# A change to a kernel

A Trainium2 kernel in raw Bass. Each change is traced through the code before it is run; then its result is given, and at the end why.

## The inputs

From the reference program:

~~~python
D_MODEL = 1024
BATCH = 1
SEQ = 256
DEPTH = 4
N_MIXERS = 3
N_A_LAYERS = (DEPTH + 2) // 3
N_B_LAYERS = (DEPTH + 1) // 3
N_C_LAYERS = DEPTH // 3
RMS_EPS = 1e-6
CONV_W = 3
NA_HEAD_DIM = 64
NA_HEADS = D_MODEL // NA_HEAD_DIM
GRID_W = 64
NA_MAX_ROWS = 8
NA_COLS = 16
NA_QCOLS = 16
NA_SPAN = NA_QCOLS + NA_COLS
HYENA_ORDER = 2
HYENA_BANDS = 16
HYENA_EMB = 1 + 2 * HYENA_BANDS
HYENA_FILTER_HIDDEN = 64
HYENA_DECAY_TARGET = 1e-2
HYENA_FAST_DECAY = 0.3
HYENA_SLOW_DECAY = 1.5
FFN_HIDDEN = ((8 * D_MODEL + 3 * 256 - 1) // (3 * 256)) * 256
DEPTH_2 = 1
N_META = 16
CHUNK = 128
META_PAD = (-N_META) % CHUNK
RET_HEADS = 8
RET_DK = 64
RET_DV = 128
RET_QK_W = RET_HEADS * RET_DK
RET_V_W = RET_HEADS * RET_DV
MLA_HEADS = 8
MLA_Q_RANK = 384
MLA_KV_RANK = 256
MLA_NOPE = 64
MLA_ROPE = 32
MLA_DV = 64
MLA_QK = MLA_NOPE + MLA_ROPE
D_FF = ((-(-8 * D_MODEL // 3) + 255) // 256) * 256
ROPE_BASE = 10000.0
GN_EPS = 1e-5
D_IN = int(sum(SPLIT_SIZES))
def setup_inputs(seed=0):
    out = dict(first_inputs(seed))
    for name, value in second_inputs(seed + 1).items():
        if name != "x":
            out[name + "_2"] = value
    return out
def setup_inputs(seed=0):
    import zlib
    import numpy as np
    out = dict(_drawn_inputs(seed))
    spreads = {}
    factors = {'b_q_norm_g': 8.0,
     'b_k_norm_g': 8.0,
     'b_rpb': 8.0,
     'c_short_b': 7.004,
     'c_f_b1': 8.0,
     'c_f_b2': 8.0,
     'c_f_freq': 8.0,
     'norm_mix_w_2': 8.0,
     'ret_gn_w_2': 8.0,
     'mla_q_norm_w_2': 8.0,
     'mla_kv_norm_w_2': 8.0,
     'norm_ffn_w_2': 7.53}
    for name, (base, spread) in spreads.items():
        noise = np.random.default_rng([zlib.crc32(name.encode()), seed]).standard_normal(out[name].shape)
        drawn = base * np.exp(spread * noise) if base else spread * noise
        out[name] = __import__('jax').numpy.asarray(drawn.astype(out[name].dtype))
    for name, factor in factors.items():
        out[name] = (out[name] * factor).astype(out[name].dtype)
    return out
~~~

## The kernel

This version passes the check below. Parts that the changes do not touch are left out, as marked.

~~~python
import math
from contextlib import ExitStack
import numpy as np
import concourse.bass as bass
from concourse import mybir
F32 = mybir.dt.float32
F32R = mybir.dt.float32r
ALU = mybir.AluOpType
ACT = mybir.ActivationFunctionType
AXX = mybir.AxisListType.X
P = 128
D = 1024
C = D // P
SEQ, META = 256, 16
L = SEQ + META
FF = 2816
FC = FF // P
DEPTH = 4
# ... lines 19 to 24 left out
NH, HD, GW, GR = 16, 64, 64, 4
# ... lines 26 to 32 left out
def _vec_layout():
    at = 0
    for name, n in (("mix_g", DEPTH * C), ("ffn_g", DEPTH * C), ("a_conv", 2 * 3 * C), ("c_conv", 3 * 24),
                    ("c_bias", 24), ("c_skip", 2 * C), ("mix_w2", C), ("ffn_w2", C), ("final_w", C), ("gn_w", C),
                    ("q_norm", QR // P), ("kv_norm", KR // P), ("q_g", 1), ("k_g", 1), ("f_b1", 1), ("f_b2", 1),
                    ("f_freq", 1)):
        VEC[name] = at
        at += n
    return at
NVEC = _vec_layout()
CON = {}
def _con_layout():
    at = 0
    for name, n in (("ident", P), ("ones", P), ("pair_ones", P), ("colmask", GW)):
        CON[name] = at
        at += n
    return at
# ... lines 50 to 54 left out
def plan():
    out, p, t, b, at = {}, 0, 0, 0, {K8: 0, K11: 0}
    seq = []
    for layer in range(DEPTH):
        seq += [(f"in{layer}", 24, K8, 24), (f"out{layer}", 8, K8, 8), (f"up{layer}", 2 * FC, K8, 2 * FC),
                (f"down{layer}", 16, K11, 8)]
    seq += [("in_ret", 24, K8, 24), ("in_mla", 6, K8, 6), ("in_gate", 16, K8, 16), ("ret_out", 8, K8, 8),
            ("mla_out", 4, K8, 8), ("w_o", 8, K8, 8), ("up4", 2 * FC, K8, 2 * FC), ("down4", 16, K11, 8)]
    for name, n, k, tiles in seq:
        out[name] = Phase(name, n, k, p, t, b, tiles, at[k])
        p, t, at[k] = p + n, t + tiles, at[k] + n
# ... lines 66 to 79 left out
YR = {"in0": 0, "in3": C, "mrg": 2 * C}
NORMS = 2 * DEPTH + 3
# ... lines 82 to 85 left out
class Chain:
    def __init__(self, eng, sem):
        self.eng, self.sem, self.n = eng, sem, 0
    def __call__(self, ins):
        self.n = self.n + 1
        ins.then_inc(self.sem, 1)
        self.eng.wait_ge(self.sem, self.n)
def build(nc, a, out):
    ctx = ExitStack()
    def sem(name):
        return ctx.enter_context(nc.semaphore(name))
# ... lines 97 to 107 left out
    x = sb("x", [P, C, L])
    hyx = overlay("hyx", [("ab", [P, 2, 2, HC], F32), ("ut", [P, 2, HC], F32), ("am", [P, 2, HC], F32)])
    mlx = overlay("mlx", [("s", [P, 3, 3, L], F32), ("pt", [P, 2, 3, L], F32)])
    xh = sb("xh", [P, C, L], F32R)
    xl = sb("xl", [P, C, L], F32R)
# ... lines 113 to 115 left out
    sumsq = sb("sumsq", [P, L])
# ... lines 117 to 120 left out
    newton = sb("newton", [P, L])
    gate = sb("gate", [P, 2, L])
    silu = sb("silu", [P, 2, L])
    up = sb("up", [P, 2, L])
    hid = sb("hid", [P, 2, L])
    filt_hid = sb("filt_hid", [FHID, SEQ])
    bank = [ctx.enter_context(nc.psum_tensor(f"bank{i}", [P, 512], F32)) for i in range(8)]
# ... lines 128 to 131 left out
    Y = [("yh", [P, C, L], F32R), ("yl", [P, C, L], F32R)]
    cm = overlay("conv", Y + [("c", [P, C, SEQ], F32), ("cv", [P, C, SEQ], F32), ("cu", [P, 2, SEQ + 2], F32)])
    att_fixed = [("qkv", [P, 24, SEQ], F32), ("bias", [P, NH, 6, GW], F32), ("nw", [P, 2, 4, SEQ], F32),
                 ("sq", [P, 2, SEQ], F32)]
    at = overlay("att", Y + att_fixed + [("s", [P, 3, 2, SEQ], F32), ("pt", [P, 2, 2, SEQ], F32),
                                         ("vt", [P, 2, 2, P], F32), ("mx", [P, 3, 2], F32), ("sm", [P, 3, 2], F32),
                                         ("rs", [P, 3, 2], F32)])
    an = overlay("att_norm", [("ms", [P, 16, SEQ], F32), ("gap", [P, 2 * C * L - 16 * SEQ], F32)] +
                 att_fixed + [("rr", [P, 16, SEQ], F32)])
# ... lines 141 to 144 left out
    rt = overlay("ret", Y + [("t", [P, 24, L], F32), ("yc", [P, RH, L], F32), ("var", [P, RH, L], F32),
                             ("vt", [P, 3, D], F32), ("e1", [P, 2, 3, L], F32), ("e2", [P, 3, L], F32),
                             ("sd", [P, 2, 3, L], F32), ("tab", [P, NRTAB], F32),
                             ("dec", [P, 2, RH], F32), ("lg", [P, 2, RH], F32)])
    ML0 = [("retyh", [P, C, L], F32R), ("retyl", [P, C, L], F32R), ("yh", [P, 4, L], F32R), ("yl", [P, 4, L], F32R)]
    ml_early = [("c", [P, 6, L], F32), ("q", [P, 2, L], F32), ("qraw", [P, L], F32), ("k", [P, 2, L], F32),
                ("kr", [P, L], F32), ("vt", [P, 3, MH * MDV], F32), ("sq", [P, 3, L], F32), ("rr", [P, 2, L], F32),
                ("ms", [P, L], F32), ("nw", [P, L], F32), ("mx", [P, 3, 3], F32), ("sm", [P, 3, 3], F32),
# ... lines 153 to 166 left out
    mg = overlay("mrg", ML0 + [("r", [P, C, L], F32)] +
                 [("yh2", [P, C, L], F32R), ("yl2", [P, C, L], F32R)])
    def v(name, m=0):
        return vec[:, bass.ds(VEC[name] + m, 1)]
    def k_(name, n, rows=P):
        return con[0:rows, CON[name]:CON[name] + n]
    ident, ones = k_("ident", P), k_("ones", P)
    A = slice(META, L)
    B = slice(0, L)
    loaded = [sem(f"panel_loaded{i}") for i in range(RING)]
    start_loaded = sem("start_loaded")
    filt_loaded = sem("filt_loaded")
    panel_hi, panel_lo, panel_used = sem("panel_hi"), sem("panel_lo"), sem("panel_used")
    bank_free = sem("proj_bank_free")
    x_hi, x_lo = sem("x_hi"), sem("x_lo")
    sumsq_done, norm_total, root_ready, rinv_ready = (sem("sumsq_done"), sem("norm_total"), sem("root_ready"),
                                                      sem("rinv_ready"))
    gate_silu, hid_ready, hid_hi, hid_lo = sem("gate_silu"), sem("hid_ready"), sem("hid_hi"), sem("hid_lo")
    y_ready, y_hi, y_lo = sem("y_ready"), sem("y_hi"), sem("y_lo")
    dve_chain, act_chain, pool_chain = sem("dve_chain"), sem("act_chain"), sem("pool_chain")
# ... lines 187 to 193 stand in the diff
    re = {s: sem(f"ret_{s}") for s in ("loaded", "lg", "silu", "rot", "roped", "vps", "vt", "e", "d", "scores", "sd",
                                       "yps", "y", "centred", "yc", "squared", "vps2", "var", "rr")}
    ms = {s: sem(f"mla_{s}") for s in ("loaded", "squared", "sums", "rr", "normed", "krot", "kr", "vps", "vt", "pt1", "qps",
# ... lines 197 to 202 stand in the diff
    def tiles_out(ph):
        return ph.t0 + ph.tiles + 4
    @block.sync
    def _(sp):
        sp.dma_start(x[:, :, A], a["xT"]).then_inc(start_loaded, 16)
        sp.dma_start(x[:, :, 0:META], a["metaT"]).then_inc(start_loaded, 16)
        sp.dma_start(vec[:], a["vec"]).then_inc(start_loaded, 16)
        sp.dma_start(con[:], a["con"]).then_inc(start_loaded, 16)
        sp.dma_start(filt_in[:], a["filt_in"]).then_inc(filt_loaded, 16)
        sp.dma_start(filt_w2[:], a["filt_w2"]).then_inc(filt_loaded, 16)
        def panels(ph, first, n):
            src, width = (a["w8"], K8 * P) if ph.k == K8 else (a["w11"], K11 * P)
            def one(i, j):
# ... lines 216 to 235 left out
        for name in ORDER:
# ... lines 237 to 240 left out
            elif name == "in1":
                panels(ph, 0, 8)
                sp.wait_ge(panel_used, ph.p0)
                sp.dma_start(at["bias"][:], a["bias"]).then_inc(bias_loaded, 16)
# ... lines 245 to 277 left out
        for m in range(C):
            sp.wait_ge(out_ready, m + 1)
            sp.dma_start(out[:, m, :], x[:, m, A]).then_inc(stored, 16)
        sp.wait_ge(stored, 16 * C)
    @block.tensor
    def _(pe):
        def panel(ph, i, j, hi, lo, cols, ready):
# ... lines 285 to 293 left out
            for tile, ks in groups:
                ps = bank[(ph.b0 + tile) % 4][:, 0:cols.stop - cols.start]
                if ph.k == K11 and j % 2 == 0:
                    pe.wait_ge(bank_free, ph.t0 + tile + 3 + 2 * i)
                elif ph.k == K8:
                    pe.wait_ge(bank_free, ph.t0 + tile + 1 + (8 if ph.name == "mla_out" else 4) * i)
                for k in ks:
                    if ready is not None and (j == 0 or (ph.k == K11 and j == 1)):
                        pe.wait_ge(ready[0], ready[1] + k + 1)
                    wc = slice(w * P, (w + 1) * P)
                    first = k == 0
                    last = k == (FC - 1 if ph.k == K11 else len(ks) - 1)
                    pe.matmul(ps, whi[:, slot, wc], hi[:, k, cols], start=first, stop=False)
                    pe.matmul(ps, whi[:, slot, wc], lo[:, k, cols], start=False, stop=False)
                    mm = pe.matmul(ps, wlo[:, slot, wc], hi[:, k, cols], start=False, stop=last)
# ... lines 309 to 323 stand in the diff
                with pe.Fori(first, rounds) as i:
                    for j in range(4):
                        panel(ph, i, j, hi, lo, cols, ready)
            else:
                for i in range(first, rounds):
                    for j in range(4):
                        panel(ph, i, j, hi, lo, cols, ready)
            for j in range(ph.n % 4):
                panel(ph, rounds, j, hi, lo, cols, None)
        def filter_layer(layer):
            if layer == 0:
                pe.wait_ge(filt_loaded, 32)
                w, y = filt_in[:, SEQ:SEQ + FHID], filt_in[:, 0:SEQ]
# ... lines 337 to 340 left out
        def attention_in(norm):
            ph = PH["in1"]
            def head_sums(i, j, m):
                pe.wait_ge(na["squared"], m + 1)
# ... lines 345 to 348 left out
                pe.matmul(bank[4 + j % 2][:, 0:SEQ], k_("pair_ones", P), at["sq"][:, j % 2, :], start=True,
                          stop=True).then_inc(na["sums"], 1)
            for j in range(4):
                panel(ph, 0, j, xh, xl, A, (x_lo, C * norm))
                if j == 0:
                    total(norm, A)
                if j >= 2:
                    head_sums(None, j - 2, j - 2)
            with pe.Fori(1, 4) as i:
                for j in range(4):
                    panel(ph, i, j, xh, xl, A, None)
                    head_sums(i, (j + 2) % 4, 4 * i + j - 2)
            for j in range(4):
                panel(ph, 4, j, xh, xl, A, None)
                if j < 2:
                    head_sums(4, j, 14 + j)
            for j in range(4):
                panel(ph, 5, j, xh, xl, A, None)
        def attention():
            ph = PH["in1"]
            pe.wait_ge(bank_free, tiles_out(ph))
            for t in range(NH + 5):
                if t % 2 == 0 and 2 <= t < NH + 2:
                    c = t // 2 - 1
                    if c:
                        pe.wait_ge(na["vt"], c)
                    for r in range(2):
                        mm = pe.transpose(bank[1][:, r * P:(r + 1) * P], at["qkv"][:, 16 + c, r * P:(r + 1) * P], ident)
                    mm.then_inc(na["vps"], 1)
# ... lines 378 to 384 stand in the diff
                    for r in range(2):
                        mm = pe.matmul(bank[4 + n % 2][:, r * SEQ:(r + 1) * SEQ],
                                       at["qkv"][rows, n // 2, r * P:(r + 1) * P],
                                       at["qkv"][rows, 8 + n // 2, :], start=True, stop=True)
                    mm.then_inc(na["scores"], 1)
                n = t - 2
                if 0 <= n < NH:
                    pe.wait_ge(na["p"], n + 1)
                    if n >= 2:
                        pe.wait_ge(na["pt"], n - 1)
                    for kt in range(2):
                        for r in range(2):
                            mm = pe.transpose(bank[6 + n % 2][:, kt * SEQ + r * P:kt * SEQ + (r + 1) * P],
                                              at["s"][:, n % 3, r, kt * P:(kt + 1) * P], ident)
                    mm.then_inc(na["turned"], 1)
                n = t - 4
                if 0 <= n < NH:
                    c = n // 2
                    pe.wait_ge(na["pt"], n + 1)
                    pe.wait_ge(na["vt"], c + 1)
                    if c >= 2:
                        pe.wait_ge(y_lo, YBASE["in1"] + c - 1)
                    rows = slice(HD * (n % 2), HD * (n % 2) + HD)
                    for kt in range(2):
                        mm = pe.matmul(bank[2 + c % 2][rows, 0:SEQ], at["vt"][:, c % 2, kt, rows],
                                       at["pt"][:, n % 2, kt, :], start=kt == 0, stop=kt == 1)
                    mm.then_inc(na["out"], 1)
            pe.wait_ge(y_lo, YBASE["in1"] + C)
        def hyena(norm):
# ... lines 414 to 425 left out
            def filter_sums(n):
# ... lines 427 to 429 left out
                for j in range(HJ):
                    for r in range(2):
                        mm = pe.matmul(sum_bank(n)[:, j:j + 1], magnitudes(n)[:, r, j * P:(j + 1) * P], ones[:, 0:1],
# ... lines 433 to 444 left out
            for j in range(4):
                panel(ph, 0, j, xh, xl, A, (x_lo, C * norm))
                if j == 0:
                    total(norm, A)
            with pe.Fori(1, 4) as i:
                for j in range(4):
                    panel(ph, i, j, xh, xl, A, None)
            pe.wait_ge(hs["tables"], 32)
            filters(0)
            for j in range(4):
                panel(ph, 4, j, xh, xl, A, None)
            for j, rows in enumerate(((), (0, 1, 2), (3, 4), ())):
                panel(ph, 5, j, xh, xl, A, None)
# ... lines 458 to 462 left out
            for n in range(4):
# ... lines 464 to 476 left out
                for i, f in enumerate((0, 2, 1, 3)):
# ... lines 478 to 493 left out
            pe.wait_ge(y_lo, YBASE["in2"] + C)
        def retention():
# ... lines 496 to 499 left out
            for i in range(8):
# ... lines 501 to 503 left out
                if i >= 2:
                    pe.wait_ge(re["vt"], i - 1)
                for r, (t0, tn) in enumerate(JT):
                    mm = pe.transpose(bank[6 + i % 2][0:tn, r * P:(r + 1) * P], rt["t"][:, 8 + i, t0:t0 + tn], ident)
                mm.then_inc(re["vps"], 1)
            pe.wait_ge(re["roped"], 8)
            pe.wait_ge(re["vt"], 8)
            for t in range(RH + 6):
                h = t
                if h < RH:
                    rows = slice(RDK * (h % 2), RDK * (h % 2) + RDK)
                    if h:
                        pe.wait_ge(re["sd"], h)
                    for r, (t0, tn) in enumerate(JT):
                        mm = pe.matmul(bank[r][0:tn, B], rt["t"][rows, 4 + h // 2, t0:t0 + tn],
                                       rt["t"][rows, h // 2, :], start=True, stop=True)
                    mm.then_inc(re["scores"], 1)
                h = t - 5
                if 0 <= h < RH:
                    pe.wait_ge(re["squared"], h + 1)
                    if h >= 2:
                        pe.wait_ge(re["var"], h - 1)
                    pe.matmul(bank[6 + h % 2][:, B], ones, gate[:, h % 2, :], start=True,
# ... lines 527 to 535 left out
                if 0 <= h < RH:
# ... lines 537 to 539 left out
                    for r, (t0, tn) in enumerate(JT):
                        mm = pe.matmul(bank[3 + h % 2][:, B], rt["vt"][0:tn, r, h * P:(h + 1) * P],
# ... lines 542 to 544 left out
        def latent():
# ... lines 546 to 549 left out
            def squares_sum(g, cn):
                pe.wait_ge(ms["squared"], g + 1)
                for i in range(cn):
                    mm = pe.matmul(bank[4 + g][:, B], ones, ml["sq"][:, i, :], start=i == 0, stop=i == cn - 1)
                mm.then_inc(ms["sums"], 1)
# ... lines 555 to 567 left out
            for r, (t0, tn) in enumerate(JT):
# ... lines 569 to 571 left out
                mm.then_inc(ms["vps"], 1)
            pe.wait_ge(bank_free, tiles_out(PH["in_gate"]))
            pe.wait_ge(ms["vt"], 3)
            for t in range(MH + 4):
# ... lines 576 to 593 left out
                if 0 <= h < MH:
# ... lines 595 to 598 left out
                    rows = slice(MDV * (h % 2), MDV * (h % 2) + MDV)
                    for r, (t0, tn) in enumerate(JT):
                        mm = pe.matmul(bank[2][rows, B], ml["vt"][0:tn, r, h * MDV:(h + 1) * MDV],
# ... lines 602 to 604 left out
                if 0 <= h < MH:
# ... lines 606 to 609 left out
                    for r, (t0, tn) in enumerate(JT):
                        mm = pe.matmul(bank[3 + r][0:tn, B], ml["q"][0:MQK, h % 2, t0:t0 + tn],
                                       ml["k"][0:MQK, h % 2, :], start=True, stop=True)
                    mm.then_inc(ms["scores"], 1)
                h = t - 3
                if 0 <= h < MH:
                    pe.wait_ge(ms["p"], h + 1)
                    for r, (t0, tn) in enumerate(JT):
                        if r == 2:
                            pe.wait_ge(ms["pt0"], h + 1)
                        elif h:
                            pe.wait_ge(ms[("pt", "pt1")[r]], h)
                        for q, (q0, qn) in enumerate(JT):
                            mm = pe.transpose(bank[6 + r % 2][0:tn, q0:q0 + qn], ml["s"][0:qn, h % 3, q, t0:t0 + tn],
                                              k_("ident", P)[0:qn, 0:qn])
                        mm.then_inc(ms["turned"], 1)
# ... lines 626 to 631 stand in the diff
                attention_in(norm)
                attention()
            elif kind == "hyena":
                hyena(norm)
            else:
                product(f"in{layer}", xh, xl, A, (x_lo, C * norm), norm)
            if layer == 0:
                filter_layer(1)
            norm += 1
            bufs = {"conv": cm, "attention": at, "hyena": hy}[kind]
            product(f"out{layer}", bufs["yh"], bufs["yl"], A, (y_lo, YBASE[f"in{layer}"]))
            product(f"up{layer}", xh, xl, A, (x_lo, C * norm), norm)
            norm += 1
            product(f"down{layer}", ffn["hh"], ffn["hl"], A, (hid_lo, FC * layer))
        product("in_ret", xh, xl, B, (x_lo, C * norm), norm)
        norm += 1
        retention()
        product("in_mla", xh, xl, B, None)
        latent()
        product("ret_out", rt["yh"], rt["yl"], B, None)
        product("mla_out", ml["yh"], ml["yl"], B, None)
        product("w_o", mg["yh2"], mg["yl2"], B, (y_lo, YBASE["mrg"]))
# ... lines 654 to 660 stand in the diff
        crossing = first + n == ph.n and ph.next_k != ph.k
        rounds = n // 4 - (1 if crossing else 0)
        def one(i, j, split):
            step(i, j, split)
        if rounds > 1:
            start = chain.n if chain else 0
            with eng.Fori(0, rounds) as i:
                if chain:
                    chain.n = start + i * per
                for j in range(4):
                    one(i, j, ph.k)
            if chain:
                chain.n = start + rounds * per
# ... lines 674 to 683 left out
    def _(act):
        link = Chain(act, act_chain)
# ... lines 686 to 692 left out
        def norm_root(norm, cols):
            act.wait_ge(norm_total, norm + 1)
# ... lines 695 to 700 left out
        def conv_tap(name, m):
            base = VEC["c_conv"] if name == "in2" else VEC["a_conv"] + (int(name[2:]) // 3) * 3 * C
            return vec[:, bass.ds(base + m, 1)]
        def first_taps(ph, first, n):
            def step(i, j, k):
# ... lines 706 to 710 left out
                else:
                    act.wait_ge(conv_in, TAPS[ph.name] - (24 if ph.name == "in3" else 0) + j + 1 + 4 * i)
                    src, dst, bias = cm["cu"][:, j % 2, 0:SEQ], cm["cv"][:, m, :], 0.0
# ... lines 714 to 716 left out
        def gates(ph, ffn_index, cols):
            w = slice(0, cols.stop - cols.start)
# ... lines 719 to 729 left out
        def y_high(ph, first, n, dst, cols, ready0):
            w = slice(0, cols.stop - cols.start)
# ... lines 732 to 736 left out
        def attention():
            ph = PH["in1"]
            def squares(i, j, k):
# ... lines 740 to 742 left out
                if not (isinstance(i, int) and m < 2):
                    act.wait_ge(na["sums"], m - 1)
                    nc.scalar.activation(an["ms"][:, m - 2, :], bank[4 + j % 2][:, 0:SEQ], ACT.Identity,
                                         bias=eps[:, 0:1], scale=1.0 / HD).then_inc(na["ms"], 1)
                nc.scalar.activation(at["sq"][:, j % 2, :], at["qkv"][:, m, :], ACT.Square).then_inc(na["squared"], 1)
# ... lines 748 to 753 left out
            link(nc.scalar.activation(an["rr"][:, 0:12, :], an["ms"][:, 0:12, :], ACT.Ln))
            for m in (14, 15):
                act.wait_ge(na["sums"], m + 1)
                nc.scalar.activation(an["ms"][:, m, :], bank[4 + m % 2][:, 0:SEQ], ACT.Identity,
                                     bias=eps[:, 0:1], scale=1.0 / HD).then_inc(na["ms"], 1)
            def split(j):
                split_hi(ph, 16, 0, j, K8)
            split(0)
            act.wait_ge(na["ms"], 16)
            link(nc.scalar.activation(an["rr"][:, 12:16, :], an["ms"][:, 12:16, :], ACT.Ln))
            split(1)
            for g in range(4):
                rr = an["rr"][:, 4 * g:4 * g + 4, :]
                nc.scalar.activation(rr, rr, ACT.Exp, scale=-0.5).then_inc(na["rr"], 1)
                act.wait_ge(na["rr"], g + 1)
                if g >= 2:
                    act.wait_ge(na["newton"], g - 1)
                nc.scalar.activation(an["nw"][:, g % 2], an["rr"][:, 4 * g:4 * g + 4, :], ACT.Square).then_inc(na["rr2"], 1)
# ... lines 772 to 778 stand in the diff
                    act.wait_ge(na["turned"], n + 1)
                    if n >= 2:
                        act.wait_ge(na["out"], n - 1)
                    nc.scalar.copy(at["pt"][:, n % 2].rearrange("p a b -> p (a b)"),
                                   bank[6 + n % 2][:]).then_inc(na["pt"], 1)
                if t % 2 == 0 and 2 <= t < NH + 2:
                    c = t // 2 - 1
                    act.wait_ge(na["vps"], c + 1)
                    if c >= 2:
                        act.wait_ge(na["out"], 2 * c - 2)
                    nc.scalar.copy(at["vt"][:, c % 2].rearrange("p a b -> p (a b)"),
                                   bank[1][:, 0:2 * P]).then_inc(na["vt"], 1)
                n = t
                if 0 <= n < NH:
                    act.wait_ge(na["biased"], n + 1)
                    for r in range(2):
                        e = nc.scalar.activation(at["s"][:, n % 3, r, :], at["s"][:, n % 3, r, :], ACT.Exp,
                                                 bias=at["mx"][:, n % 3, r:r + 1],
                                                 accum_out=at["sm"][:, n % 3, r:r + 1])
                    e.then_inc(na["exp"], 1)
        def hyena():
# ... lines 800 to 815 left out
            for j, rows in enumerate(((), (0, 1, 2), (3, 4), ())):
# ... lines 817 to 826 left out
        def retention():
# ... lines 828 to 831 left out
            for i in range(8):
                act.wait_ge(re["vps"], i + 1)
                nc.scalar.copy(rt["vt"][:, 0:2, i * P:(i + 1) * P],
                               bank[6 + i % 2][:, 0:2 * P].rearrange("p (a b) -> p a b", a=2))
                nc.scalar.copy(rt["vt"][0:JT[2][1], 2, i * P:(i + 1) * P],
                               bank[6 + i % 2][0:JT[2][1], 2 * P:3 * P]).then_inc(re["vt"], 1)
# ... lines 838 to 855 left out
            for t in range(RH + 6):
# ... lines 857 to 865 left out
                if 0 <= h < RH:
# ... lines 867 to 871 left out
                    nc.scalar.activation(gate[:, h % 2, :], rt["yc"][:, h, :], ACT.Square).then_inc(re["squared"], 1)
# ... lines 873 to 877 left out
            nc.scalar.activation(rt["var"][:], rt["var"][:], ACT.Exp, scale=-0.5).then_inc(re["rr"], 1)
        def latent():
# ... lines 880 to 885 left out
            for g, (c0, cn) in enumerate(groups):
                if g:
                    split_hi(ph, 0, 1, 0, K8)
                    act.wait_ge(ms["sums"], 1)
                nc.scalar.activation(ml["sq"][:, 0:cn, :], ml["c"][:, c0:c0 + cn, :],
                                     ACT.Square).then_inc(ms["squared"], 1)
            split_hi(ph, 0, 1, 1, K8)
            for g, (c0, cn) in enumerate(groups):
                act.wait_ge(ms["sums"], g + 1)
                link(nc.scalar.activation(ml["rr"][:, g, :], bank[4 + g][:, B], ACT.Ln, bias=eps[:, 0:1],
                                          scale=1.0 / (cn * P)))
            for g in range(2):
                nc.scalar.activation(ml["rr"][:, g, :], ml["rr"][:, g, :], ACT.Exp, scale=-0.5).then_inc(ms["rr"], 1)
# ... lines 899 to 901 left out
            for r, (t0, tn) in enumerate(JT):
                act.wait_ge(ms["vps"], r + 1)
                nc.scalar.copy(ml["vt"][0:tn, r, :], bank[4 + r][0:tn, :]).then_inc(ms["vt"], 1)
# ... lines 905 to 909 left out
            for t in range(MH + 3):
                h = t
                if h < MH:
# ... lines 913 to 917 left out
                    if h >= 2:
                        act.wait_ge(ms["scores"], h - 1)
# ... lines 920 to 928 left out
                if 0 <= h < MH:
                    act.wait_ge(ms["max"], h + 1)
                    if h >= 3:
                        act.wait_ge(ms["turned"], 3 * (h - 2))
                    for r, (t0, tn) in enumerate(JT):
                        e = nc.scalar.activation(ml["s"][0:tn, h % 3, r, :], bank[3 + r][0:tn, B], ACT.Exp,
                                                 bias=ml["mx"][0:tn, h % 3, r:r + 1], scale=MQK ** -0.5,
                                                 accum_out=ml["sm"][0:tn, h % 3, r:r + 1])
                    e.then_inc(ms["exp"], 1)
                h = t - 3
                if 0 <= h < MH:
                    turned(h, 2)
            act.wait_ge(bank_free, tiles_out(ph))
            for half in range(2):
# ... lines 943 to 948 stand in the diff
        for p in range(RING):
            act.wait_ge(loaded[p], 16)
            nc.scalar.copy(whi[:, p, 0:K8 * P], raw[:, p, 0:K8 * P]).then_inc(panel_hi, 1)
# ... lines 952 to 963 stand in the diff
                    filter_sine(1)
            elif kind == "attention":
                attention()
            else:
                hyena()
            only_split(PH[f"out{layer}"])
            norm_root(norm, A)
            norm += 1
            gates(PH[f"up{layer}"], layer, A)
            only_split(PH[f"down{layer}"])
        norm_root(norm, B)
        norm += 1
        only_split(PH["in_ret"])
# ... lines 977 to 992 left out
        norm_root(norm, B)
    @block.gpsimd
    def _(pool):
        link = Chain(pool, pool_chain)
        pool.wait_ge(start_loaded, 64)
        def decay_products():
            for h in range(RH):
                pool.wait_ge(re["e"], h + 1)
                e1 = rt["e1"][:, h % 2].rearrange("p a b -> p (a b)")
                nc.gpsimd.tensor_tensor(e1, e1, rt["e2"][:].rearrange("p a b -> p (a b)"),
                                        ALU.mult).then_inc(re["d"], 1)
        def mask_bias():
            pool.wait_ge(bias_loaded, 16)
# ... lines 1006 to 1015 stand in the diff
                s, base = bank_free, PH["down4"].t0 + 4
            else:
                s, base = x_hi, C * norm
            pool.wait_ge(s, base + 1)
            link(nc.gpsimd.tensor_tensor(sumsq[:, cols], x[:, 0, cols], x[:, 0, cols], ALU.mult))
            start = link.n
            with pool.Fori(1, C) as m:
                link.n = start + 2 * (m - 1)
                pool.wait_ge(s, base + 1 + m)
                link(nc.gpsimd.tensor_tensor(square[:, cols], x[:, m, cols], x[:, m, cols], ALU.mult))
                link(nc.gpsimd.tensor_tensor(sumsq[:, cols], sumsq[:, cols], square[:, cols], ALU.add))
            link.n = start + 2 * (C - 1)
            nc.gpsimd.memset(square[:, 0:2], 0.0).then_inc(sumsq_done, 1)
# ... lines 1029 to 1031 left out
    def _(dve):
        link = Chain(dve, dve_chain)
        V = nc.vector
# ... lines 1035 to 1041 left out
        def norm_inv(norm, cols):
# ... lines 1043 to 1045 left out
            link(V.tensor_tensor(newton[:, cols], rinv[:, cols], rinv[:, cols], ALU.mult))
            link(V.tensor_tensor(newton[:, cols], newton[:, cols], mean_sq[:, cols], ALU.mult))
            link(V.tensor_scalar(newton[:, cols], newton[:, cols], -0.5, 1.5, ALU.mult, ALU.add))
            V.tensor_tensor(rinv[:, cols], rinv[:, cols], newton[:, cols], ALU.mult).then_inc(rinv_ready, 1)
            dve.wait_ge(rinv_ready, norm + 1)
        def x_parts(m, gain, cols, norm):
            V.tensor_scalar(xh[:, m, cols], x[:, m, cols], gain, None, ALU.mult).then_inc(x_hi, 1)
            dve.wait_ge(x_hi, C * norm + m + 1)
# ... lines 1054 to 1056 left out
        def residual(ph, gain, cols, norm, next_cols):
            w = slice(0, cols.stop - cols.start)
            def step(i, j, k):
# ... lines 1060 to 1062 left out
                if not half or j % 2:
# ... lines 1064 to 1066 left out
                    if norm < NORMS - 1:
# ... lines 1068 to 1071 left out
        def scaled(ph, first, n, dst, keep=None):
            def step(i, j, k):
# ... lines 1074 to 1077 left out
                cols = A if d.shape[-1] == SEQ else B
# ... lines 1079 to 1085 left out
        def feed_forward(ph, index, cols):
            w = slice(0, cols.stop - cols.start)
# ... lines 1088 to 1098 left out
                    split_lo(ph, 0, i, j, k)
                    if j == 2:
                        low(i, 0)
                    return
                V.tensor_tensor(up[:, s, w], ps, rinv[:, cols], ALU.mult).then_inc(bank_free, 1)
                dve.wait_ge(bank_free, ph.t0 + j + 5 + 4 * i)
                dve.wait_ge(gate_silu, g0 + s + 1 + 2 * i)
                V.tensor_tensor(hid[:, s, w], silu[:, s, w], up[:, s, w], ALU.mult).then_inc(hid_ready, 1)
                split_lo(ph, 0, i, j, k)
                if j == 3:
                    low(i, 1)
            dve_steps(ph, 0, ph.n, step)
        def short_conv(layer):
# ... lines 1112 to 1117 stand in the diff
                w = VEC["a_conv"] + ai * 3 * C
                dve.wait_ge(panel_used, ph.p0 + 8 + j + 1 + 4 * i)
                V.tensor_tensor(up[:, j % 2, 0:SEQ], bank[(ph.b0 + j) % 4][:, 0:SEQ], rinv[:, A],
                                ALU.mult).then_inc(bank_free, 1)
                dve.wait_ge(bank_free, ph.t0 + 8 + j + 5 + 4 * i)
                V.tensor_tensor(cu[:, 1:SEQ + 1], up[:, j % 2, 0:SEQ], cm["c"][:, m, :], ALU.mult).then_inc(conv_in, 1)
                split_lo(ph, 8, i, j, k)
                dve.wait_ge(first_tap, TAPS[ph.name] + j + 1 + 4 * i)
                for t in (1, 2):
                    link(V.scalar_tensor_tensor(out=cv, in0=cu[:, t:t + SEQ], scalar=vec[:, bass.ds(w + t * C + m, 1)],
                                                in1=cv, op0=ALU.mult, op1=ALU.add))
            dve_steps(ph, 8, 8, conv_step, link, 8)
            ready0, y0 = YR[f"in{layer}"], YBASE[f"in{layer}"]
            def step(i, j, k):
                m = j + 4 * i
                dve.wait_ge(panel_used, ph.p0 + 16 + j + 1 + 4 * i)
                V.tensor_tensor(up[:, j % 2, 0:SEQ], bank[(ph.b0 + j) % 4][:, 0:SEQ], rinv[:, A],
                                ALU.mult).then_inc(bank_free, 1)
                dve.wait_ge(bank_free, ph.t0 + 16 + j + 5 + 4 * i)
                V.tensor_tensor(hid[:, j % 2, 0:SEQ], up[:, j % 2, 0:SEQ], cm["cv"][:, m, :],
# ... lines 1138 to 1140 left out
                V.tensor_tensor(cm["yl"][:, m, A], hid[:, j % 2, 0:SEQ], cm["yh"][:, m, A].bitcast(F32),
                                ALU.subtract).then_inc(y_lo, 1)
            dve_steps(ph, 16, 8, step)
        def y_from_bank(bufs, c, ps, cols, y0):
            V.tensor_copy(bufs["yh"][:, c, cols], ps).then_inc(y_hi, 1)
            dve.wait_ge(y_hi, y0 + c + 1)
            V.tensor_tensor(bufs["yl"][:, c, cols], ps, bufs["yh"][:, c, cols].bitcast(F32),
                            ALU.subtract).then_inc(y_lo, 1)
        def attention():
            ph = PH["in1"]
            dve_steps(ph, 0, 16, scaled(ph, 0, 16, lambda j, m: at["qkv"][:, m, :]))
            value = scaled(ph, 16, 8, lambda j, m: at["qkv"][:, 16 + m, :])
            value(0, 0, K8)
            value(0, 1, K8)
# ... lines 1155 to 1174 stand in the diff
                    dve.wait_ge(na["scores"], n + 1)
                    if n >= 3:
                        dve.wait_ge(na["turned"], n - 2)
                    for r in range(2):
                        b = at["bias"][:, n, 2 - 2 * r:6 - 2 * r, :].rearrange("p j k -> p (j k)")
                        e = V.scalar_tensor_tensor(out=at["s"][:, n % 3, r, :],
                                                   in0=bank[4 + n % 2][:, r * SEQ:(r + 1) * SEQ],
                                                   scalar=0.25 * HD ** -0.5, in1=b, op0=ALU.mult, op1=ALU.add)
                    link(e)
# ... lines 1184 to 1189 stand in the diff
                    link(V.reciprocal(at["rs"][:, n % 3, :], at["sm"][:, n % 3, :]))
                    for r in range(2):
                        e = V.tensor_scalar(at["s"][:, n % 3, r, :], at["s"][:, n % 3, r, :],
                                            at["rs"][:, n % 3, r:r + 1], None, ALU.mult)
                    e.then_inc(na["p"], 1)
                n = t - 5
                if 0 <= n < NH and n % 2:
                    dve.wait_ge(na["out"], n + 1)
                    y_from_bank(at, n // 2, bank[2 + n // 2 % 2][:, 0:SEQ], A, YBASE["in1"])
        def hyena():
            ph = PH["in2"]
            link(V.memset(hy["rawz"][:], 0.0))
            def conv_step(i, j, k):
# ... lines 1203 to 1205 left out
                V.tensor_tensor(rz[:, 1:SEQ + 1], bank[(ph.b0 + j) % 4][:, 0:SEQ], rinv[:, A],
# ... lines 1207 to 1221 left out
            def filters(n):
# ... lines 1223 to 1226 left out
                for part, op in enumerate((ALU.add, ALU.subtract)):
# ... lines 1228 to 1246 left out
            for n in range(4):
# ... lines 1248 to 1270 left out
                for j in range(HJ):
# ... lines 1272 to 1274 left out
                    link(V.tensor_scalar(t, z[:, cc, :], v("c_skip", order * C + cc), None, ALU.mult))
# ... lines 1276 to 1282 left out
                    if order:
                        y_from_bank(hy, cc, dst, A, YBASE["in2"])
        def retention():
# ... lines 1286 to 1298 left out
            for h in range(RH):
                dve.wait_ge(re["scores"], h + 1)
# ... lines 1301 to 1303 left out
                for r, (t0, tn) in enumerate(JT):
# ... lines 1305 to 1308 left out
        def retention_out():
# ... lines 1310 to 1314 left out
            for h in range(RH):
# ... lines 1316 to 1319 left out
                if h == 0:
                    dve.wait_ge(re["rr"], 1)
# ... lines 1322 to 1327 left out
        def latent():
# ... lines 1329 to 1332 left out
            for g, (c0, cn, gain) in enumerate(((0, QR // P, "q_norm"), (QR // P, KR // P, "kv_norm"))):
                dve.wait_ge(ms["rr"], g + 1)
                rr = ml["rr"][:, g, :]
                link(V.tensor_scalar(ml["ms"][:], bank[4 + g][:, B], 1.0 / (cn * P), EPS, ALU.mult, ALU.add))
                link(V.tensor_tensor(ml["nw"][:], rr, rr, ALU.mult))
                link(V.tensor_tensor(ml["nw"][:], ml["nw"][:], ml["ms"][:], ALU.mult))
                link(V.tensor_scalar(ml["nw"][:], ml["nw"][:], -0.5, 1.5, ALU.mult, ALU.add))
                link(V.tensor_tensor(rr, rr, ml["nw"][:], ALU.mult))
                for i in range(cn):
                    c = ml["c"][:, c0 + i, :]
                    e = V.scalar_tensor_tensor(out=c, in0=c, scalar=v(gain, i), in1=ml["rr"][:, g, :], op0=ALU.mult,
# ... lines 1344 to 1347 left out
            rope = slice(NOPE, MQK)
# ... lines 1349 to 1353 left out
            for t in range(MH + 5):
# ... lines 1355 to 1359 left out
                if 0 <= h < MH:
                    dve.wait_ge(ms["exp"], h + 1)
                    for r, tn in ((0, P), (2, JT[2][1])):
                        s = slice(0, 2) if r == 0 else slice(2, 3)
                        link(V.reciprocal(ml["rs"][0:tn, h % 3, s], ml["sm"][0:tn, h % 3, s]))
                    for r, (t0, tn) in enumerate(JT):
# ... lines 1366 to 1369 left out
                if h < MH:
                    q = ml["q"][0:MQK, h % 2, :]
                    dve.wait_ge(ms["qraw"], h + 1)
                    if h >= 2:
                        dve.wait_ge(ms["scores"], h - 1)
# ... lines 1375 to 1379 left out
                if 0 <= h < MH:
                    dve.wait_ge(ms["scores"], h + 1)
                    for r, (t0, tn) in enumerate(JT):
# ... lines 1383 to 1391 left out
        for m in range(C):
            x_parts(m, v("mix_g", m), A, 0)
            if m in (3, 5, 7):
                p = m // 2 - 1
                dve.wait_ge(panel_hi, p + 1)
                V.tensor_tensor(wlo[:, p, 0:K8 * P], raw[:, p, 0:K8 * P], whi[:, p, 0:K8 * P].bitcast(F32),
                                ALU.subtract).then_inc(panel_lo, 1)
        def filter_argument(layer):
            dve.wait_ge(filt_ps, layer + 1)
            F_, S_ = slice(0, FHID), slice(0, SEQ)
            arg, turns, r = up[F_, 0, S_], up[F_, 1, S_], filt_x[:]
            bias = v(("f_b1", "f_b2")[layer])[F_, :]
            link(V.tensor_scalar(arg, bank[6][F_, S_], bias, v("f_freq")[F_, :], ALU.add, ALU.mult))
            link(V.tensor_scalar(turns, arg, 1 / (2 * math.pi), ROUND, ALU.mult, ALU.add))
            link(V.tensor_scalar(turns, turns, -ROUND, None, ALU.add))
            link(V.scalar_tensor_tensor(out=arg, in0=turns, scalar=-TWO_PI_HI, in1=arg, op0=ALU.mult, op1=ALU.add))
            link(V.scalar_tensor_tensor(out=arg, in0=turns, scalar=-TWO_PI_LO, in1=arg, op0=ALU.mult, op1=ALU.add))
# ... lines 1409 to 1416 stand in the diff
                short_conv(layer)
                if layer == 0:
                    filter_argument(1)
            elif kind == "attention":
                attention()
            else:
                hyena()
            residual(PH[f"out{layer}"], ("ffn_g", layer * C), A, norm, A)
            norm_inv(norm, A)
            norm += 1
            feed_forward(PH[f"up{layer}"], layer, A)
            last = layer == DEPTH - 1
            residual(PH[f"down{layer}"], ("mix_w2", 0) if last else ("mix_g", (layer + 1) * C), A, norm,
                     B if last else A)
# ... lines 1431 to 1465 left out
        for m in range(C):
            V.scalar_tensor_tensor(out=x[:, m, A], in0=x[:, m, A], scalar=v("final_w", m), in1=rinv[:, A],
                                   op0=ALU.mult, op1=ALU.mult).then_inc(out_ready, 1)
    ctx.close()
def shape_constants():
# ... lines 1471 to 1473 left out
    con[:, CON["ones"]:CON["ones"] + P] = 1
# ... lines 1475 to 1479 left out
    def rope(rows, half, first):
        inv = (f(10000.0) ** (-np.arange(half, dtype=f) / f(half))).astype(f)
        ang = (np.arange(L, dtype=f)[:, None] * inv[None]).astype(f)
        cos, sin, rot = np.ones((P, L), f), np.zeros((P, L), f), np.zeros((P, P), f)
# ... lines 1484 to 1524 left out
def lay_out(w):
    cols = lambda t: t.reshape(-1, P).T
# ... lines 1527 to 1542 left out
    for layer in range(DEPTH):
        ts = tiles(mix_in[layer])
        if KINDS[layer] == "conv":
            ts = ts[8:24] + ts[0:8]
        add(ts)
        add(tiles(mix_out[layer]))
        add_ffn(w["f_w13"][layer][:, :FF], w["f_w13"][layer][:, FF:], w["f_w2"][layer])
# ... lines 1550 to 1579 left out
def kernel(**inputs):
# ... lines 1581 to 1586 left out
    out = nc.dram_tensor("out", (P, C, SEQ), F32, kind="ExternalOutput").ap()
# ... lines 1588 to 1590 left out
~~~

## The check

Each version is built for the chip and then run in the instruction-level simulator with its race detector on. The run must end, and the outputs must be finite and agree with the reference within bounds. A version can fail by a data race, a semaphore race, a deadlock, NaN or inf, wrong values, a read of memory that it has not written, or a refusal by the build. The simulator fills memory that was never written with NaN and refuses most reads of bytes that still belong to an earlier tile.

## Change 1, to the kernel above

~~~diff
--- before.py
+++ after.py
@@ -187,7 +187,7 @@
     eps_set = sem("eps_set")
     filt_ps, filt_arg, filt_sin = sem("filt_ps"), sem("filt_arg"), sem("filt_sin")
     bias_loaded, bias_masked = sem("bias_loaded"), sem("bias_masked")
-    na = {s: sem(f"na_{s}") for s in ("squared", "sums", "ms", "rr", "rr2", "newton", "vps", "vt", "qk", "scores",
+    na = {s: sem(f"na_{s}") for s in ("near_one", "squared", "sums", "ms", "rr", "rr2", "newton", "vps", "vt", "qk", "scores",
                                       "biased", "exp", "p", "turned", "pt", "out")}
     hs = {s: sem(f"hy_{s}") for s in ("tables", "filter_in", "F", "fr", "ab", "abs", "am", "norm", "inv", "Hps", "H",
                                       "turned", "ut", "U", "Y", "back", "z")}
@@ -197,6 +197,7 @@
                                        "qraw", "rot", "q", "kps", "k", "scores", "max", "exp", "p", "turned0",
                                        "turned", "pt0", "pt", "out")}
     gate_on = sem("gate_on")
+    first_squares = sem("first_squares")
     conv_in, first_tap = sem("conv_in"), sem("first_tap")
     out_ready, stored = sem("out_ready"), sem("stored")
     block = ctx.enter_context(nc.Block())
@@ -309,15 +310,21 @@
                     w += 1
             mm.then_inc(panel_used, 1)
         def total(norm, cols):
-            pe.wait_ge(sumsq_done, norm + 1)
-            pe.matmul(bank[7][:, cols], ones, sumsq[:, cols], start=True, stop=True).then_inc(norm_total, 1)
+            if norm:
+                pe.wait_ge(sumsq_done, norm)
+                mm = pe.matmul(bank[7][:, cols], ones, sumsq[:, cols], start=True, stop=True)
+            else:
+                pe.wait_ge(first_squares, 1)
+                for k in range(C):
+                    mm = pe.matmul(bank[7][:, cols], ones, cm["cv"][:, k, :], start=k == 0, stop=k == C - 1)
+            mm.then_inc(norm_total, 1)
         def product(name, hi, lo, cols, ready, norm=None):
             ph = PH[name]
             rounds, first = ph.n // 4, 0
             if norm is not None:
                 for j in range(4):
                     panel(ph, 0, j, hi, lo, cols, ready)
-                    if j == (2 if norm == 0 else 0):
+                    if j == 0 and norm:
                         total(norm, cols)
                 first = 1
             if rounds - first > 1:
@@ -378,7 +385,9 @@
                 n = t
                 if n < NH:
                     if n == 0:
-                        pe.wait_ge(na["qk"], 2)
+                        pe.wait_ge(na["qk"], 3)
+                    if n == NH // 2:
+                        pe.wait_ge(na["qk"], 4)
                     if n >= 2:
                         pe.wait_ge(na["biased"], n - 1)
                     rows = slice(HD * (n % 2), HD * (n % 2) + HD)
@@ -626,6 +635,7 @@
             pe.wait_ge(y_lo, YBASE["mla"] + 4)
         pe.wait_ge(start_loaded, 64)
         filter_layer(0)
+        total(0, A)
         norm = 0
         for layer, kind in enumerate(KINDS):
             if kind == "attention":
@@ -654,7 +664,7 @@
         product("up4", xh, xl, B, (x_lo, C * norm), norm)
         norm += 1
         product("down4", ffn["hh"], ffn["hl"], B, (hid_lo, FC * DEPTH))
-        pe.wait_ge(sumsq_done, norm + 1)
+        pe.wait_ge(sumsq_done, norm)
         pe.matmul(bank[7][:, B], ones, sumsq[:], start=True, stop=True).then_inc(norm_total, 1)
         assert norm + 1 == NORMS
     def steps(eng, ph, first, n, step, chain=None, per=0, ahead=4):
@@ -772,7 +782,7 @@
                 split(2 + g)
             split(6)
             split(7)
-            act.wait_ge(na["qk"], 2)
+            act.wait_ge(na["qk"], 4)
             for t in range(NH + 4):
                 n = t - 3
                 if 0 <= n < NH:
@@ -943,6 +953,8 @@
                 g = ml["g"][:, 8 * half:8 * half + 8, :]
                 nc.scalar.activation(g, g, ACT.Sigmoid).then_inc(gate_on, 1)
         act.wait_ge(eps_set, 1)
+        act.wait_ge(start_loaded, 64)
+        nc.scalar.activation(cm["cv"][:], x[:, :, A], ACT.Square).then_inc(first_squares, 1)
         def filter_sine(layer):
             act.wait_ge(filt_arg, layer + 1)
             nc.scalar.activation(filt_hid[:], filt_x[:], ACT.Sin).then_inc(filt_sin, 1)
@@ -952,12 +964,12 @@
         norm = 0
         for layer, kind in enumerate(KINDS):
             ph = PH[f"in{layer}"]
-            if layer == 0:
-                filter_sine(0)
             norm_root(norm, A)
             norm += 1
             if kind == "conv":
                 only_split(ph, 0, 8)
+                if layer == 0:
+                    filter_sine(0)
                 first_taps(ph, 8, 8)
                 y_high(ph, 16, 8, cm["yh"], A, YR[f"in{layer}"])
                 if layer == 0:
@@ -1006,10 +1018,16 @@
             bias = at["bias"][:].rearrange("p h j k -> p (h j) k")
             mask = k_("colmask", GW).unsqueeze(1).broadcast_to([P, NH * 6, GW])
             nc.gpsimd.tensor_tensor(bias, bias, mask, ALU.add).then_inc(bias_masked, 1)
-        for norm in range(NORMS):
+        def newton_products():
+            for g in range(4):
+                pool.wait_ge(na["rr2"], g + 1)
+                nw = an["nw"][:, g % 2]
+                nc.gpsimd.tensor_tensor(nw, nw, an["ms"][:, 4 * g:4 * g + 4, :], ALU.mult).then_inc(na["near_one"], 1)
+        for norm in range(1, NORMS):
             cols = A if norm < 2 * DEPTH else B
             if norm == 3:
                 mask_bias()
+                newton_products()
             if norm == 2 * DEPTH + 1:
                 decay_products()
             if norm == NORMS - 1:
@@ -1112,6 +1130,8 @@
             ph, ai = PH[f"in{layer}"], layer // 3
             link(V.memset(cm["cu"][:], 0.0))
             dve_steps(ph, 0, 8, scaled(ph, 0, 8, lambda j, m: cm["c"][:, m, :]))
+            if layer == 0:
+                filter_argument(0)
             def conv_step(i, j, k):
                 m = j + 4 * i
                 cu, cv = cm["cu"][:, j % 2], cm["cv"][:, m, :]
@@ -1155,20 +1175,21 @@
             value(0, 2, K8)
             for g in range(4):
                 value(0 if g == 0 else 1, (3 + g) % 4, K8)
-                dve.wait_ge(na["rr2"], g + 1)
+                dve.wait_ge(na["near_one"], g + 1)
                 rr = an["rr"][:, 4 * g:4 * g + 4, :]
                 nw = an["nw"][:, g % 2]
-                link(V.tensor_tensor(nw, nw, an["ms"][:, 4 * g:4 * g + 4, :], ALU.mult))
                 V.scalar_tensor_tensor(out=rr, in0=nw, scalar=-3.0, in1=rr, op0=ALU.add,
                                        op1=ALU.mult).then_inc(na["newton"], 1)
             value(1, 3, K8)
             dve.wait_ge(na["newton"], 4)
-            for s, g in enumerate(("q_g", "k_g")):
-                qk = at["qkv"][:, 8 * s:8 * s + 8, :]
-                V.scalar_tensor_tensor(out=qk, in0=qk, scalar=v(g), in1=an["rr"][:, 8 * s:8 * s + 8, :],
-                                       op0=ALU.mult, op1=ALU.mult).then_inc(na["qk"], 1)
+            def gained(g):
+                w = slice(4 * g, 4 * g + 4)
+                V.scalar_tensor_tensor(out=at["qkv"][:, w, :], in0=at["qkv"][:, w, :], scalar=v(("q_g", "k_g")[g // 2]),
+                                       in1=an["rr"][:, w, :], op0=ALU.mult, op1=ALU.mult).then_inc(na["qk"], 1)
+            for g in (0, 2, 3):
+                gained(g)
             dve.wait_ge(bias_masked, 1)
-            dve.wait_ge(na["qk"], 2)
+            dve.wait_ge(na["qk"], 3)
             for t in range(NH + 6):
                 n = t
                 if 0 <= n < NH:
@@ -1184,6 +1205,9 @@
                     link(V.tensor_reduce(at["mx"][:, n % 3, :], at["s"][:, n % 3], AXX, ALU.max))
                     V.tensor_scalar(at["mx"][:, n % 3, :], at["mx"][:, n % 3, :], -1.0, None,
                                     ALU.mult).then_inc(na["biased"], 1)
+                if t == 0:
+                    gained(1)
+                    dve.wait_ge(na["qk"], 4)
                 n = t - 1
                 if 0 <= n < NH:
                     dve.wait_ge(na["exp"], n + 1)
@@ -1409,8 +1433,6 @@
             V.tensor_scalar(r, arg, PI_IN, -PI_IN, ALU.min, ALU.max).then_inc(filt_arg, 1)
         norm = 0
         for layer, kind in enumerate(KINDS):
-            if layer == 0:
-                filter_argument(0)
             norm_inv(norm, A)
             norm += 1
             if kind == "conv":
~~~

### Trace

1. The hunks in order.
 - Semaphores: `na["near_one"]` and `first_squares` are added.
 - PE `total`: for norm 0 it sums `cm["cv"]` over eight matmuls into bank 7; for the others it waits `sumsq_done >= norm`. `product` no longer calls it for norm 0.
 - PE attention: `na["qk"]` thresholds become 3 at n = 0 and 4 at n = 8.
 - PE start: `total(0, A)` follows `filter_layer(0)`. The closing wait becomes `sumsq_done >= norm`.
 - ACT: it waits `qk >= 4` before its loop. It squares `x` into `cm["cv"]` at the start. `filter_sine(0)` moves after `only_split(ph, 0, 8)`.
 - Pool: `newton_products` runs at norm 3, and the norm loop starts at 1.
 - DVE: `filter_argument(0)` moves after the first eight tiles, the `nw * ms` product leaves DVE, and the gain is applied in quarters, quarter 1 inside t = 0.

2. Semaphore number. The two additions join `na` (16 names before), `hs` (17), `re` (19), `ms` (25) and a few dozen singles. That stays well below the 256 that the Trainium skill's overview gives per core.

3. Are the first squares written before they are read? ACT runs `act.wait_ge(start_loaded, 64)`. Four DMAs add 16 each, so 64 means all four landed, both halves of `x` included. Input `x[:, :, A]` and output `cm["cv"]` are both [P, 8, 256]. PE waits `first_squares >= 1`, and has waited `start_loaded, 64` for `ones`. The group has start at k = 0 and stop at k = 7 in `bank[7][:, 16:272]`, 256 columns in one bank, with no other matmul in between. The DVE read of `filter_layer(0)`'s result is of bank 6. Closed.

4. Who next overwrites `cv`? `first_taps` on ACT writes it after `norm_root(0)` has waited `norm_total >= 1`, which the eighth matmul increments. DVE's taps on `cv` come after `first_tap`. The initial memset touches `cu`, and tiles 0 to 7 write `cm["c"]`; both are separate fields. When `residual` of out0 rewrites `x`, the ACT read is behind `first_squares`, `norm_total` and the root. Closed.

5. The shifted count of `sumsq_done`. Pool now increments once for each norm 1 to NORMS - 1 = 10. Norm 1 makes it 1, and `total(1)` waits 1. Norm 5 makes it 5, and `total` waits 5. The last iteration makes it 10; the closing PE wait uses norm = NORMS - 1 = 10. No threshold passes early and none is unreachable. Pool still takes `x_hi, C * norm`: for norm 1 it waits 9, 10, ..., 16. Its chain starts at zero with `link.n` counted from there, 1 + 14 per norm. No printed line besides `total` and the close waits on this semaphore. Is `sumsq` rewritten while PE reads it? Norm 2's first product follows `x_hi >= 17`, produced by DVE after norm 1's `rinv_ready`, hence after norm 1's `norm_total`. Closed.

6. Can the moved filter work deadlock? ACT's `filter_sine(0)` waits `filt_arg >= 1`. DVE gives it after tiles 0 to 7, which need PE panels 0 to 7, their low parts from DVE, and high parts from ACT's start loop and `only_split(ph, 0, 8)`, already issued. `filt_ps >= 1` comes from PE before any panel. PE's `filter_layer(1)` follows the whole of in0 and needs the sine, while nothing in DVE tiles 0 to 7 needs `filter_layer(1)`. ACT then enters `first_taps`. No cycle.

7. Does `filter_argument(0)` damage `up`? Tiles 0 to 7 write `cm["c"]` directly. The argument is built in `up[F_, 0]` and `up[F_, 1]` with each step linked. The last operation reads `up[F_, 0]` into `filt_x`, and the next step, j = 0, writes `up[:, 0]`. This is a write after a read on one engine; the Trainium skill's PSUM page has a strict FIFO and its Vector page says the next operation does not start until the pipe empties. Its warning concerns read after write, which is not the case here. `filt_x` is next written after `filt_ps >= 2`, behind `filt_sin`. The DVE chain picks up `start = chain.n` after these links, and conv_step keeps 2 links by 4 tiles = 8. Bank 6 is read while PE uses banks 0 to 3. Closed.

8. `newton_products`. The norms are 0 and 1 for layer 0, 2 for in1, 3 for up1. Pool enters the norm 3 iteration after summing norm 2, so it is free during attention. `mask_bias` first needs only the bias DMA. For g = 0, Pool waits `rr2 >= 1` and multiplies nw[0] by ms rows 0 to 3; ACT waited `ms >= 16` before it, so those rows are complete. DVE waits `near_one >= 1`, then computes (nw - 3) * rr. ACT at g = 2 rewrites nw[0] after `newton >= 1`, which lies behind both Pool and DVE at g = 0. g = 3 uses nw[1] and `newton >= 2`. All operands are fp32 SBUF, [P, 4, 256], partitions unchanged, so Pool may take them and no core reads another's partitions. Values are as before: each factor is -2 and the 0.25 in the score cancels both.

9. Does `ms` survive? It overlays `yh`/`yl` of `att`. Those are written at t = 6 and later by DVE, long after `near_one >= 4`. Closed.

10. The delayed quarter and the overlay of `rr`. `rr` starts where `s` starts. `s` takes 3*2*256 = 1536 elements (rows 0 to 5), `pt` 1024 (rows 6 to 9), `vt` 512 (rows 10, 11), then `mx`, `sm`, `rs` in row 12. Is row 4 to 7 overwritten before `gained(1)` reads it? At t = 0 DVE writes `s[:, 0]`, rows 0 and 1, and `mx` in row 12; `gained(0)` and `gained(3)` have completed because DVE waited `qk >= 3`. `gained(1)` then reads rows 4 to 7, and `dve.wait_ge(na["qk"], 4)` finishes it. `s[:, 1]` at t = 1 is rows 2, 3; `s[:, 2]`, rows 4, 5, comes at t = 2. ACT's `pt` and `vt`, rows 6 to 11, wait for `qk >= 4`. Closed.

11. Score operands. Heads n = 0 to 7 read q chunks 0 to 3 and k chunks 8 to 11: quarters 0 and 2, inside count 3, since DVE's increments are in the order 0, 2, 3, 1. At n = 8 PE reads chunks 4 and 12; it has just waited 4. Gains use `g // 2`: q_g for 0, 1 and k_g for 2, 3. Meanwhile `gained(1)` writes chunks 4 to 7, disjoint from what heads 0 and 1 read.

12. Progress at t = 0. PE scores head 0 after qk = 3; DVE biases it, then issues `gained(1)` without needing `exp`. ACT passes qk = 4, then `biased >= 1`. DVE only waits `exp >= 1` at t = 1. Banks 4 and 5 from the head sums were drained by ACT before `ms`, which is behind qk. No cycle.

13. Weighing. No fault follows from the printed lines. The riskiest new access is `gained(1)` reading `rr` rows 4 to 7 after `s` has begun to overwrite the region. It is closed by `act.wait_ge(na["qk"], 4)` and by DVE's wait for 4 before `s[:, 2]` is touched. Unprinted waits on `sumsq_done` or a start-up overlay sharing `cv` are the remaining doubt. The forecast is a pass.

Verdict before the run: it passes the check (chance of passing: 88 in 100).

### Result

The version failed with a data race.

~~~text
RaceCondition: Single-core race (core 0)
WRITE(up) without proper synchronization with prior op READ(up) which is DVE instruction #51, but this WRITE is only synchronized with DVE instructions through #50.
Prior Instruction I-10324 : DVE TensorScalarPtr wait:S[dve_chain]>=10 out=[dt.float32@start_filt_x_set:[[256, 64], [1, 256]]] in=[dt.float32@up_set:[[544, 64], [1, 256]], 3.1415925, -3.1415925] op0=AluOpType.min reverse0=False op1=AluOpType.max reverse1=False apply_transpose=False is_tensor_scalar_addr=False is_scalar_tensor_tensor=False is_tensor_tensor_scan=False negate_second_output=False  update:S[filt_arg]++1
Current Instruction I-10335 : DVE TensorTensor wait:S[panel_used]>=R[DVE_tmp_10332] out=[dt.float32@up_set:[[544, 128], [1, 256]]] in=[dt.float32@bank0_set:[[512, 128], [1, 256]], dt.float32@rinv_set+16:[[272, 128], [1, 256]]] op=AluOpType.mult  update:S[proj_bank_free]++1
~~~

## Trying a fix

The prior READ is the clamp that ends `filter_argument(0)`: it reads `up[F_, 0, S_]`, waits `dve_chain >= 10` for the linked operation before it, and increments only `filt_arg`. The WRITE is `conv_step` j = 0, `up[:, 0, 0:SEQ]` from `bank0` and `rinv`; its wait on `panel_used` concerns PE. DVE's own waits thus cover instructions through #50 and miss the clamp, #51. The change moved `filter_argument(0)` from before `norm_inv` to directly before the conv steps, so the clamp's unlinked read now meets that write. Step 7 took queue order for completion. A repair can make DVE wait for `filt_arg >= 1` before the steps. Right after the moved call is enough; `filter_argument(1)` keeps its passing place before `residual`, and the printed quarter gains have their `qk` waits.

~~~diff
--- before.py
+++ after.py
@@ -1133,4 +1133,5 @@
             if layer == 0:
                 filter_argument(0)
+                dve.wait_ge(filt_arg, 1)
             def conv_step(i, j, k):
                 m = j + 4 * i
~~~

The clamp raises `filt_arg` to 1 when it completes, so the write of `up[:, 0]` is ordered after its read. The wait needs no other engine, and the second increment comes from DVE after this wait, so neither a deadlock nor an early pass arises. `dve_chain` counts stay as they are. The remaining risk is a fault further on, in the Pool products, the delayed quarter or a left-out line; the printed waits there hold, so a pass is likely. Chance of passing: 88 in 100.

The patched version passed the check.

The run confirms that one DVE wait on `filt_arg`, placed after the moved call, ends the reported race and uncovers no further fault; the patched version was not run on a chip. It cures the fault, and the moved call stays. The same wait directly before `dve_steps(ph, 8, 8, conv_step, link, 8)` would order the same pair.

## Why change 1 failed

The rule comes from the message: on DVE a write after a read of the same bytes needs a wait or an explicit drain that covers the reader's completion. In the passing kernel ACT ran `filter_sine(0)`, which waits for `filt_arg`, before `norm_root(0, A)`. `norm_inv` on DVE likely waits for the resulting `root_ready` (that line is left out). Harm on a chip is unclear: the Vector page describes a flush, but adds that an instruction not held starts earlier.

The trace in hindsight. Step 7 went wrong. It found the exact pair, "The last operation reads `up[F_, 0]` into `filt_x`, and the next step, j = 0, writes `up[:, 0]`", and closed it with "a strict FIFO" and the flush. It left out the Vector page's qualification that an instruction not held starts earlier.

The printed code showed the gap: the clamp has no `link`, and the first wait in `conv_step` is on `panel_used`. Elsewhere DVE waits for its own increments, as in `dve.wait_ge(bank_free, ph.t0 + 8 + j + 5 + 4 * i)` before reading `up`.

Step 6 followed the moved work only for deadlock, and did not list the ordering lost when `filter_sine(0)` left its place before `norm_root`. Step 13 then ranked `gained(1)` as the riskiest access; the patched version passed with that access unchanged.

To carry over. When a block of DVE work that uses a shared scratch buffer moves in raw Bass, check that each of its reads and writes of that buffer is covered by a completion wait or an explicit drain before the next access that conflicts with it, even on the same engine, and list the waits through other engines that covered it in the old place.
